# A change to a kernel

A Trainium2 kernel in Tile. Each change is traced through the code before it is run; then its result is given, and at the end why.

## The inputs

From the reference program:

~~~python
D_MODEL = 1024
BATCH = 1
SEQ = 512
DEPTH = 2
SB_HEADS = 4
SB_DIM = 64
DIFF_HEADS = 4
DIFF_QK_DIM = 64
DIFF_V_DIM = 2 * DIFF_QK_DIM
MLA_HEADS = 4
MLA_NOPE = 64
MLA_ROPE = 32
MLA_V = 64
MLA_Q_RANK = 256
MLA_KV_RANK = 128
MIX_WIDTH = SB_HEADS * SB_DIM + DIFF_HEADS * DIFF_V_DIM + MLA_HEADS * MLA_V
W_IN_SPLITS = (
    SB_HEADS * SB_DIM,
    SB_HEADS * SB_DIM,
    SB_HEADS * SB_DIM,
    DIFF_HEADS * 2 * DIFF_QK_DIM,
    DIFF_HEADS * 2 * DIFF_QK_DIM,
    DIFF_HEADS * DIFF_V_DIM,
    MLA_Q_RANK,
    MLA_KV_RANK,
    MLA_ROPE,
)
W_IN_COLS = sum(W_IN_SPLITS)
D_FF = 2816
PLE_DIM = 256
ROPE_THETA = 500000.0
PARTIAL_ROT = DIFF_QK_DIM // 4
Q_BLOCK = 128
EPS = 1e-6
kernel_name = 'hybrid_sb_diff_mla_macaron_trunk'
_drawn_inputs = setup_inputs
def setup_inputs(seed: int = 0) -> dict:
    key = jax.random.key(seed)
    ks = jax.random.split(key, 32)
    f32 = jnp.float32
    def w(k, shape, fan_in):
        return jax.random.normal(k, shape, f32) * (fan_in ** -0.5)
    def gain(k, shape):
        return 1.0 + 0.02 * jax.random.normal(k, shape, f32)
    L, D = DEPTH, D_MODEL
    return {
        'x': jax.random.normal(ks[0], (BATCH, SEQ, D), f32),
        'p': jax.random.normal(ks[1], (DEPTH, BATCH, SEQ, PLE_DIM), f32),
        'positions': jnp.broadcast_to(jnp.arange(SEQ, dtype=jnp.int32), (BATCH, SEQ)),
        'norm_ffn1': gain(ks[2], (L, D)),
        'w_ffn1_gu': w(ks[3], (L, D, 2 * D_FF), D),
        'w_ffn1_down': w(ks[4], (L, D_FF, D), D_FF),
        'norm_mix': gain(ks[5], (L, D)),
        'w_in': w(ks[6], (L, D, W_IN_COLS), D),
        'mla_q_norm': gain(ks[7], (L, MLA_Q_RANK)),
        'mla_w_uq': w(ks[8], (L, MLA_Q_RANK, MLA_HEADS * (MLA_NOPE + MLA_ROPE)), MLA_Q_RANK),
        'mla_kv_norm': gain(ks[9], (L, MLA_KV_RANK)),
        'mla_w_ukv': w(ks[10], (L, MLA_KV_RANK, MLA_HEADS * (MLA_NOPE + MLA_V)), MLA_KV_RANK),
        'diff_lambda_q1': 0.1 * jax.random.normal(ks[11], (L, DIFF_QK_DIM), f32),
        'diff_lambda_k1': 0.1 * jax.random.normal(ks[12], (L, DIFF_QK_DIM), f32),
        'diff_lambda_q2': 0.1 * jax.random.normal(ks[13], (L, DIFF_QK_DIM), f32),
        'diff_lambda_k2': 0.1 * jax.random.normal(ks[14], (L, DIFF_QK_DIM), f32),
        'diff_subln': gain(ks[15], (L, DIFF_V_DIM)),
        'w_out': w(ks[16], (L, MIX_WIDTH, D), MIX_WIDTH),
        'norm_ffn2': gain(ks[17], (L, D)),
        'w_ffn2_gu': w(ks[18], (L, D, 2 * D_FF), D),
        'w_ffn2_down': w(ks[19], (L, D_FF, D), D_FF),
        'norm_ple': gain(ks[20], (L, D)),
        'w_ple_gate': w(ks[21], (L, D, D), D),
        'w_ple_proj': w(ks[22], (L, PLE_DIM, D), PLE_DIM),
        'norm_final': gain(ks[23], (D,)),
    }
def setup_inputs(seed=0):
    import zlib
    import numpy as np
    out = dict(_drawn_inputs(seed))
    spreads = {}
    factors = {'norm_ffn1': 4.646,
     'mla_q_norm': 8.0,
     'mla_kv_norm': 8.0,
     'diff_subln': 15.041,
     'norm_ffn2': 6.753,
     'norm_ple': 64.0,
     'norm_final': 8.46}
    for name, (base, spread) in spreads.items():
        noise = np.random.default_rng([zlib.crc32(name.encode()), seed]).standard_normal(out[name].shape)
        drawn = base * np.exp(spread * noise) if base else spread * noise
        out[name] = __import__('jax').numpy.asarray(drawn.astype(out[name].dtype))
    for name, factor in factors.items():
        out[name] = (out[name] * factor).astype(out[name].dtype)
    return out
~~~

## The kernel

This version passes the check below. Parts that the changes do not touch are left out, as marked.

~~~python
import math
import numpy as np
import concourse.bass as bass
import concourse.bacc as bacc
import concourse.tile as tile
from concourse import mybir
from concourse.bass_utils import run_bass_kernel_spmd
F32 = mybir.dt.float32
F32R = mybir.dt.float32r
I32 = mybir.dt.int32
AF = mybir.ActivationFunctionType
ALU = mybir.AluOpType
AX = mybir.AxisListType
PSUM = bass.MemoryType.PSUM
P = 128
S = 512
D = 1024
KD = D // P
# ... lines 19 to 22 left out
EPS = 1e-6
NEG = -1.0e30
# ... lines 25 to 32 left out
def _chunk_plan():
    plan = []
    def ffn(n):
        for lo, hi in HALVES:
            for j in range(lo, hi):
                plan.append((('g', n, j), KD * P))
                plan.append((('v', n, j), KD * P))
            for m in range(KD):
                plan.append((('dn', n, lo, m, 0), 6 * P))
                plan.append((('dn', n, lo, m, 1), 5 * P))
    ffn(1)
    for c in range(4):
        plan.append((('in', c * P), KD * P))
    for k0, k1 in ((0, 3), (3, 6), (6, 8)):
        plan.append((('sv', k0, k1), (k1 - k0) * 288))
# ... lines 48 to 66 stand in the diff
PLAN = _chunk_plan()
WCOLS = sum(c for _, c in PLAN)
def _layer_weights(z, l):
    def kt(w):
        return w.reshape(-1, P, w.shape[1]).transpose(1, 0, 2)
    gu = {1: kt(z['w_ffn1_gu'][l]), 2: kt(z['w_ffn2_gu'][l])}
    dn = {1: kt(z['w_ffn1_down'][l]), 2: kt(z['w_ffn2_down'][l])}
    win, wout = kt(z['w_in'][l]), kt(z['w_out'][l])
    pp, pg = kt(z['w_ple_proj'][l]), kt(z['w_ple_gate'][l])
    uq = z['mla_w_uq'][l].reshape(256, 4, 96)
    uq = kt(np.concatenate([uq[:, :, :64].reshape(256, 256), uq[:, :, 64:].reshape(256, 128)], axis=1))
    ukv = z['mla_w_ukv'][l].reshape(P, 4, 128)
    ukv = np.concatenate([ukv[:, :, :64].reshape(P, 256), ukv[:, :, 64:].reshape(P, 256)], axis=1)
    sv = np.concatenate([win[:, :, 512:768], win[:, :, 2688:2720]], axis=2)
    parts = []
    for key, cols in PLAN:
# ... lines 83 to 86 left out
        elif t == 'dn':
            _, n, lo, m, half = key
            k0, k1 = (lo, lo + 6) if half == 0 else (lo + 6, lo + 11)
# ... lines 90 to 100 left out
        elif t == 'out':
            _, k0, k1, m0, m1 = key
# ... lines 103 to 120 left out
def _constants():
# ... lines 122 to 134 left out
    m_strict = np.where(k > q, 0.0, NEG).astype(np.float32)[:, :P]
# ... lines 136 to 149 left out
def _pieces(v, n):
    out = []
    for i in range(n):
        if i == n - 1:
            out.append(float(np.float32(v)))
        else:
            e = math.floor(math.log2(abs(v))) - 11
            p = math.floor(v / 2.0 ** e) * 2.0 ** e
# ... lines 158 to 171 stand in the diff
        self.offs, o = [], 0
        for l in range(depth):
            o = 0
            for _, cols in PLAN:
                self.offs.append(o)
                o += P * cols
        self.loaded, self.next_load, self.next_use = {}, 0, 0
    def t2(self, shape=(P, S), dt=F32, name='t2'):
        return self.temps.tile(list(shape), dt, name=name, tag='t2')
# ... lines 181 to 188 stand in the diff
        nc = self.nc
        l, key, cols = self.chunks[i]
        raw = self.wp.tile([P, cols], F32, name='raw', tag='raw')
        o = self.offs[i]
        nc.sync.dma_start(out=raw, in_=self.a['wts'][l, o:o + P * cols].rearrange('(p c) -> p c', p=P))
        hi = self.wp.tile([P, cols], F32R, name='whi', tag='whi')
        lo = self.wp.tile([P, cols], F32R, name='wlo', tag='wlo')
        nc.scalar.copy(out=hi, in_=raw)
        nc.vector.tensor_tensor(out=lo, in0=raw, in1=hi.bitcast(F32), op=ALU.subtract)
        self.loaded[i] = (hi, lo)
    def weights(self, l, key, ahead=2):
        i = self.next_use
        assert self.chunks[i][:2] == (l, key), (self.chunks[i], l, key)
        while self.next_load <= min(i + ahead, len(self.chunks) - 1):
            self._load(self.next_load)
            self.next_load += 1
        self.next_use += 1
        return self.loaded.pop(i)
    def mm3(self, ps, wh, wl, xh, xl, start, stop):
        mm = self.nc.tensor.matmul
        mm(ps, wh, xh, start=start, stop=False)
        mm(ps, wh, xl, start=False, stop=False)
        mm(ps, wl, xh, start=False, stop=stop)
    def split(self, hi, lo, src, scale=None):
        nc = self.nc
        if scale is None:
            nc.scalar.copy(out=hi, in_=src)
            nc.vector.tensor_tensor(out=lo, in0=src, in1=hi.bitcast(F32), op=ALU.subtract)
        else:
            nc.scalar.activation(hi, src, AF.Copy, scale=scale)
            nc.vector.scalar_tensor_tensor(lo, src, scale, hi.bitcast(F32), op0=ALU.mult, op1=ALU.subtract)
    def colsum(self, ss):
        h, l = self.t2(dt=F32R, name='ssh'), self.t2(dt=F32R, name='ssl')
        self.split(h, l, ss)
        ps = self.bank('sum')
        self.nc.tensor.matmul(ps, self.ones_r, h, start=True, stop=False)
        self.nc.tensor.matmul(ps, self.ones_r, l, start=False, stop=True)
# ... lines 226 to 241 stand in the diff
        for t in tiles:
            sq = self.t2(name='sq')
            nc.scalar.activation(sq, t, AF.Square)
            if ss is None:
                ss = sq
            else:
                n = self.t2(name='ss')
                nc.vector.tensor_tensor(out=n, in0=ss, in1=sq, op=ALU.add)
                ss = n
        return ss
    def norm_rstd(self):
        return self.rsqrt(self.colsum(self.sumsq(self.res)), D)
# ... lines 254 to 256 left out
    def operand(self, name, l, r=None):
        xs = []
        for q in range(2):
            xh, xl = self.quad(name='xh'), self.quad(name='xl')
            for i in range(4):
                k = 4 * q + i
                src = self.res[k]
                if r is not None:
                    src = self.t2(name='u')
                    self.nc.vector.tensor_tensor(out=src, in0=self.res[k], in1=r, op=ALU.mult)
                self.split(xh[:, i], xl[:, i], src, self.gain(name, l, k))
                xs.append((xh[:, i], xl[:, i]))
        return xs
    def setup(self):
        nc, a = self.nc, self.a
        self.res = [self.const.tile([P, S], F32, name=f'res{k}') for k in range(KD)]
        for k in range(KD):
            nc.sync.dma_start(out=self.res[k], in_=a['xT'][k * P:(k + 1) * P, :])
        cst = self.const.tile([P, 8 + P + P + S], F32, name='cst')
        nc.scalar.dma_start(out=cst, in_=a['cst'])
        self.gains = self.const.tile([P, NG], F32, name='gains')
        nc.scalar.dma_start(out=self.gains, in_=a['gains'])
        self.cc = cst[:, 0:8]
# ... lines 280 to 289 stand in the diff
        nc.gpsimd.dma_start(out=posi, in_=a['pos'].broadcast_to([P, S]))
        pos = self.t2(name='pos')
        nc.vector.tensor_copy(pos, posi)
        tabs = []
        for c in (0, 4):
            s, co = self.sincos(pos, self.cc[:, c:c + 1])
            st = self.const.tile([P, S], F32, name=f'sin{c}')
            nc.vector.tensor_scalar(st, s, self.cc[:, c + 1:c + 2], None, op0=ALU.mult)
            ct = self.const.tile([P, S], F32, name=f'cos{c}')
# ... lines 299 to 303 left out
        self.rope_d, self.rope_m = tabs
# ... lines 305 to 308 left out
        lam = self.const.tile([P, self.depth], F32, name='lam')
        lv = self.t2((P, DEPTH * 4 * 64), name='lv')
        nc.gpsimd.dma_start(out=lv, in_=a['lam'].broadcast_to([P, DEPTH * 4 * 64]))
        lv = lv.rearrange('p (l f d) -> p l f d', l=DEPTH, f=4)
        pr = self.t2((P, DEPTH, 2, 64), name='lpr')
        for i in range(2):
# ... lines 315 to 320 stand in the diff
            li = 0.8 - 0.6 * math.exp(-0.3 * l)
            nc.vector.tensor_tensor(out=lam[:, l:l + 1], in0=dot[:, 2 * l:2 * l + 1],
                                    in1=dot[:, 2 * l + 1:2 * l + 2], op=ALU.subtract)
            nc.vector.tensor_scalar(lam[:, l:l + 1], lam[:, l:l + 1], li, None, op0=ALU.add)
            nc.vector.tensor_scalar(self.sub_gain[:, l:l + 1], self.gain('diff_subln', l, 0), 1.0 - li, None,
                                    op0=ALU.mult)
        self.lam = lam
    def sincos(self, pos, inv):
# ... lines 329 to 334 left out
        for scale in (2.0 ** 11, 1.0):
# ... lines 336 to 338 left out
            for i, c in enumerate(pc):
                if i < 2:
                    v.scalar_tensor_tensor(r, n, -c, r, op0=ALU.mult, op1=ALU.add)
                elif first:
                    v.tensor_scalar(lo, n, -c, None, op0=ALU.mult)
                    first = False
                else:
                    v.scalar_tensor_tensor(lo, n, -c, lo, op0=ALU.mult, op1=ALU.add)
        v.tensor_tensor(out=r, in0=r, in1=lo, op=ALU.add)
# ... lines 348 to 353 stand in the diff
        nc.scalar.activation(c, t, AF.Sin)
        return s, c
    def ffn(self, l, n, hook=None):
        nc = self.nc
        x = self.operand(f'norm_ffn{n}', l)
        r = self.norm_rstd()
        for half, (lo, hi) in enumerate(HALVES):
# ... lines 361 to 365 left out
            for j in range(lo, hi):
                banks = []
                for t in 'gv':
                    wh, wl = self.weights(l, (t, n, j))
                    ps = self.bank(t)
                    for k in range(KD):
                        c = slice(k * P, (k + 1) * P)
                        self.mm3(ps, wh[:, c], wl[:, c], x[k][0], x[k][1], k == 0, k == KD - 1)
# ... lines 374 to 379 stand in the diff
                self.split(hid[j - lo][0], hid[j - lo][1], v)
                if hook and half == 0 and j == lo + 2:
                    hook()
            for m in range(KD):
                ps = self.bank('dn')
                k = 0
                for part in range(2):
                    wh, wl = self.weights(l, ('dn', n, lo, m, part))
                    for i in range(6 - part):
                        c = slice(i * P, (i + 1) * P)
# ... lines 390 to 402 stand in the diff
            wh, wl = self.weights(l, key)
            for k in range(key[1], key[2]):
                c = slice((k - key[1]) * n, (k - key[1] + 1) * n)
                for t in range(4):
                    ts = slice(t * P, (t + 1) * P)
                    xh, xl = x[k][0][:, ts], x[k][1][:, ts]
                    mm = self.nc.tensor.matmul
                    mm(banks[t][:, 0:n], xh, wh[:, c], start=k == 0, stop=False)
# ... lines 411 to 435 stand in the diff
        self.nc.tensor.matmul(o, qs[:, q0:q0 + P], khh[:, q0:], start=True, stop=False)
        self.nc.tensor.matmul(o, qs[:, q0:q0 + P], kll[:, q0:], start=False, stop=True)
        return o
    def transposed(self, at, qt, a):
        nb = 4 - qt
        ps = self.bank('tr')
        for b in range(nb):
            self.nc.tensor.transpose(ps[:, b * P:(b + 1) * P], a[:, b * P:(b + 1) * P], self.ident)
        src = ps[:, 0:nb * P].rearrange('p (b q) -> p b q', b=nb)
        sl = (slice(None), slice(qt, 4), slice(qt * P, (qt + 1) * P))
        self.split(at[0][sl], at[1][sl], src)
    def av_stacked(self, at, v):
        ps = self.bank('av')
        for kt in (3, 2, 1, 0):
            n = (kt + 1) * P
            for i in range(2):
                self.nc.tensor.matmul(ps[:, 0:n], v(kt), at[i][:, kt, 0:n], start=kt == 3 and i == 0,
                                      stop=kt == 0 and i == 1)
        return ps
    def fold(self, ps, m, rows):
        t = self.t2(name='fold')
        self.nc.scalar.copy(out=t[0:64], in_=ps[64:128])
        self.nc.vector.tensor_tensor(out=m[rows], in0=ps[0:64], in1=t[0:64], op=ALU.add)
    def new_at(self):
        return self.quad(name='ath'), self.quad(name='atl')
    def v_stack(self, vs, t, src):
        s = src.rearrange('p (h d) -> p h d', h=4)
        self.split(vs[:, t, :, 0:64], vs[:, t, :, 64:128], s)
    def rotate(self, t, tabs, groups, half, n=P):
        nc = self.nc
        sw = self.sw[self.nsw % 2]
        self.nsw += 1
        for g in groups:
            nc.gpsimd.dma_start(out=sw[g:g + half], in_=t[g + half:g + 2 * half])
            nc.gpsimd.dma_start(out=sw[g + half:g + 2 * half], in_=t[g:g + half])
        c, s = self.t2(name='rc'), self.t2(name='rs')
        nc.vector.tensor_tensor(out=c[0:n], in0=t[0:n], in1=tabs[0][0:n], op=ALU.mult)
        nc.vector.tensor_tensor(out=s[0:n], in0=sw[0:n], in1=tabs[1][0:n], op=ALU.mult)
        nc.vector.tensor_tensor(out=c[0:n], in0=c[0:n], in1=s[0:n], op=ALU.add)
        return c
    def softmax_part(self, ps, n, scale):
        nc = self.nc
        z, e = self.t2(name='z'), self.t2(name='e')
        nm, sm, r = self.sm(name='nm'), self.sm(name='sum'), self.sm(name='rec')
        nc.vector.tensor_tensor_reduce(out=z[:, 0:n], in0=ps, in1=self.m_incl[:, 0:n], scale=-scale, scalar=3.0e38,
                                       op0=ALU.add, op1=ALU.min, accum_out=nm)
# ... lines 482 to 569 stand in the diff
            ch, cl = self.t2(dt=F32R, name='ch'), self.t2(dt=F32R, name='cl')
# ... lines 571 to 583 stand in the diff
                ps = self.rotate(t, self.rope_m, (0, 32, 64, 96), 16)
# ... lines 585 to 649 stand in the diff
            wh, wl = self.weights(l, ('out', k0, k1, m0, m0 + step))
            for m in range(m0, m0 + step):
                ps = self.bank('wo')
                for k in range(k0, k1):
# ... lines 654 to 670 stand in the diff
                ps = self.bank('pp')
                for k in range(2):
# ... lines 673 to 680 stand in the diff
            wh, wl = self.weights(l, ('pg', m))
            ps = self.bank('pg')
            for k in range(KD):
                c = slice(k * P, (k + 1) * P)
# ... lines 685 to 690 stand in the diff
    def final(self):
        nc = self.nc
        r = self.norm_rstd()
        for k in range(KD):
            t = self.t2(name='fin')
            nc.vector.scalar_tensor_tensor(t, self.res[k], self.gain('norm_final', 0, k), r, op0=ALU.mult,
                                           op1=ALU.mult)
            nc.sync.dma_start(out=self.out[k * P:(k + 1) * P, :], in_=t)
    def run(self):
# ... lines 700 to 708 stand in the diff
    with ExitStack() as ctx:
        Body(tc, ctx, a, out, depth).run()
def kernel(**inputs):
# ... lines 712 to 714 left out
    aps = {k: nc.dram_tensor(f'in_{k}', v.shape, mybir.dt.from_np(v.dtype), kind='ExternalInput').ap()
           for k, v in arrays.items()}
    out = nc.dram_tensor('out', (D, S), F32, kind='ExternalOutput').ap()
# ... lines 718 to 721 left out
~~~

## The check

Each version is built for the chip and then run in the instruction-level simulator with its race detector on. The run must end, and the outputs must be finite and agree with the reference within bounds. A version can fail by a data race, a semaphore race, a deadlock, NaN or inf, wrong values, a read of memory that it has not written, or a refusal by the build. The simulator fills memory that was never written with NaN and refuses most reads of bytes that still belong to an earlier tile. Tile gives a tile its slot at its first write; tiles of one tag take their slots in the order in which the code first writes them, while other ready work may be reordered; a deadlock over slots is found when the kernel is built. The race detector takes semaphore waits and drains, with what follows from them, as order. Queue order serves between TensorE's matmuls and transposes, except in the row-tile case below; on another engine it does not order a compute instruction's write after an earlier compute instruction's read, whatever the distance. It also counts as data races, when nothing orders them, two engines on one PSUM bank and 32-partition quadrant, reads included; two matmuls from different row tiles of one tiling mode into one bank and quadrant; and two Pool instructions in which different Q7 cores both read or both write the same 16 partitions, the cores being counted from each operand's start partition. A wait on an engine's compute instruction covers its earlier compute instructions. Most reads of SBUF or PSUM bytes last written under another tensor's name are refused, padding included.

## Change 1, to the kernel above

~~~diff
--- before.py
+++ after.py
@@ -48,19 +48,21 @@
     for k0 in range(0, KD, 2):
         plan.append((('dv', k0, k0 + 2), 2 * 512))
     for h in range(4):
+        if h == 1:
+            for c in range(3):
+                plan.append((('in', 2304 + c * P), KD * P))
         plan.append((('in', 768 + h * P), KD * P))
         plan.append((('in', 1280 + h * P), KD * P))
-    for c in range(3):
-        plan.append((('in', 2304 + c * P), KD * P))
-    plan.append((('uq',), 2 * 384))
-    plan.append((('ukv',), 512))
+        if h == 1:
+            plan.append((('uq',), 2 * 384))
+            plan.append((('ukv',), 512))
+    for m in range(0, KD, 4):
+        plan.append((('pp', m, m + 4), 2 * 4 * P))
     for k0, k1 in ((0, 2), (2, 6), (6, 8)):
         step = 8 // (k1 - k0)
         for m in range(0, KD, step):
             plan.append((('out', k0, k1, m, m + step), 1024))
     ffn(2)
-    for m in range(0, KD, 4):
-        plan.append((('pp', m, m + 4), 2 * 4 * P))
     for m in range(KD):
         plan.append((('pg', m), KD * P))
     return plan
@@ -158,14 +160,42 @@
             out.append(p)
             v -= p
     return out
+MM = 0.2133
+FILL = {'sb': 2.6, 'df': 2.7, 'ml': 1.6}
+LAG = 1
+class Feeder:
+    def __init__(self, gen):
+        self.gen, self.debt, self.end = gen, 0.0, False
+    def step(self):
+        try:
+            y = next(self.gen)
+        except StopIteration:
+            self.end = True
+            return None
+        return y
+    def run(self, us):
+        self.debt += us
+        while self.debt > 0 and not self.end:
+            y = self.step()
+            if y is None:
+                self.debt = 0.0
+                return
+            self.debt -= y
+    def until(self, ready):
+        while not ready() and not self.end:
+            y = self.step()
+            assert y is not None or self.end
+            self.debt -= y or 0.0
+        self.debt = max(self.debt, -5.0)
 class Body:
     def __init__(self, tc, ctx, a, out, depth=DEPTH):
         self.tc, self.nc, self.a, self.out, self.depth = tc, tc.nc, a, out, depth
         pool = lambda name, bufs, **kw: ctx.enter_context(tc.tile_pool(name=name, bufs=bufs, **kw))
         self.const = pool('const', 1)
-        self.wp = pool('wp', 3)
+        self.wp = pool('wp', 2)
         self.quads = pool('quads', 10)
-        self.temps = pool('temps', 27)
+        self.temps = pool('temps', 35)
+        self.act_set = None
         self.small = pool('small', 24)
         self.ps = pool('ps', 8, space=PSUM)
         self.chunks = [(l, key, cols) for l in range(depth) for key, cols in PLAN]
@@ -181,8 +211,11 @@
     def quad(self, shape=(P, 4, S), dt=F32R, name='q8'):
         return self.quads.tile(list(shape), dt, name=name, tag='q8')
     def sm(self, w=1, name='sm'):
-        return self.small.tile([P, w], F32, name=name, tag='sm', padded_shape=None) if False else \
-            self.small.tile([P, w], F32, name=name, tag='sm')
+        return self.small.tile([P, w], F32, name=name, tag='sm')
+    def table(self, name):
+        if self.act_set != name:
+            self.act_set = name
+            self.tc.keep_in_program_order(self.nc.scalar.preload_act_table_set(name))
     def bank(self, name='bank'):
         return self.ps.tile([P, S], F32, name=name, tag='bank')
     def _load(self, i):
@@ -226,16 +259,16 @@
         return ps
     def rsqrt(self, ps, n):
         nc = self.nc
+        self.table('natural_log_exp_and_others')
         x, y, t = self.t2(name='rx'), self.t2(name='ry'), self.t2(name='rt')
-        nc.vector.tensor_scalar(x, ps, 1.0 / n, EPS, op0=ALU.mult, op1=ALU.add)
+        nc.scalar.activation(x, ps, AF.Identity, scale=1.0 / n, bias=self.eps)
         nc.scalar.activation(y, x, AF.Ln)
         nc.scalar.activation(y, y, AF.Exp, scale=-0.5)
-        nc.vector.tensor_tensor(out=t, in0=y, in1=y, op=ALU.mult)
+        nc.scalar.activation(t, y, AF.Square)
         nc.vector.tensor_tensor(out=t, in0=t, in1=x, op=ALU.mult)
         nc.vector.tensor_scalar(t, t, -0.5, 1.5, op0=ALU.mult, op1=ALU.add)
-        r = self.t2(name='R')
-        nc.vector.tensor_tensor(out=r, in0=y, in1=t, op=ALU.mult)
-        return r
+        nc.vector.tensor_tensor(out=x, in0=y, in1=t, op=ALU.mult)
+        return x
     def sumsq(self, tiles):
         nc = self.nc
         ss = None
@@ -280,10 +313,12 @@
         self.ident = cst[:, 8:8 + P]
         self.m_strict = cst[:, 8 + P:8 + 2 * P]
         self.m_incl = cst[:, 8 + 2 * P:]
-        self.ones = self.const.tile([P, S], F32, name='ones')
-        nc.vector.memset(self.ones, 1.0)
+        self.eps = self.const.tile([P, 1], F32, name='eps')
+        nc.vector.memset(self.eps, EPS)
+        ones = self.t2(name='ones')
+        nc.vector.memset(ones, 1.0)
         self.ones_r = self.const.tile([P, P], F32R, name='ones_r')
-        nc.vector.tensor_copy(self.ones_r, self.ones[:, 0:P])
+        nc.vector.tensor_copy(self.ones_r, ones[:, 0:P])
     def setup_late(self):
         nc, a = self.nc, self.a
         posi = self.t2(dt=I32, name='posi')
@@ -315,6 +350,7 @@
             nc.vector.tensor_tensor(out=pr[:, :, i], in0=lv[:, :, 2 * i], in1=lv[:, :, 2 * i + 1], op=ALU.mult)
         dot = self.sm(DEPTH * 2, name='ldot')
         nc.vector.tensor_reduce(out=dot, in_=pr.rearrange('p l f d -> p (l f) d'), axis=AX.X, op=ALU.add)
+        self.table('natural_log_exp_and_others')
         nc.scalar.activation(dot, dot, AF.Exp)
         self.sub_gain = self.const.tile([P, self.depth], F32, name='sub_gain')
         for l in range(self.depth):
@@ -348,6 +384,7 @@
         lim = 3.1415925
         v.tensor_scalar(r, r, -lim, lim, op0=ALU.max, op1=ALU.min)
         s, c = self.t2(name='sin'), self.t2(name='cos')
+        self.table('silu_and_others')
         nc.scalar.activation(s, r, AF.Sin)
         nc.scalar.activation(t, r, AF.Abs)
         v.tensor_scalar(t, t, -1.0, math.pi / 2.0, op0=ALU.mult, op1=ALU.add)
@@ -374,6 +411,7 @@
                     banks.append(ps)
                 g, s, v = self.t2(name='g'), self.t2(name='s'), self.t2(name='v')
                 nc.vector.tensor_tensor(out=g, in0=banks[0], in1=r, op=ALU.mult)
+                self.table('silu_and_others')
                 nc.scalar.activation(s, g, AF.Silu)
                 nc.vector.tensor_tensor(out=v, in0=banks[1], in1=r, op=ALU.mult)
                 nc.vector.tensor_tensor(out=v, in0=v, in1=s, op=ALU.mult)
@@ -390,13 +428,14 @@
                         self.mm3(ps, wh[:, c], wl[:, c], hid[k][0], hid[k][1], k == 0, k == 10)
                         k += 1
                 nc.vector.scalar_tensor_tensor(self.res[m], ps, 0.5, self.res[m], op0=ALU.mult, op1=ALU.add)
-    def proj_t(self, l, key, x):
+    def proj_t(self, l, key, x, box):
         wh, wl = self.weights(l, key)
         ps = self.bank('pt')
         for k in range(KD):
             c = slice(k * P, (k + 1) * P)
             self.mm3(ps, wh[:, c], wl[:, c], x[k][0], x[k][1], k == 0, k == KD - 1)
-        return ps
+            yield 3 * MM
+        box.append(ps)
     def proj_n(self, l, keys, x, n):
         banks = [self.bank('pn') for _ in range(4)]
         for key in keys:
@@ -411,25 +450,33 @@
                     mm(banks[t][:, 0:n], xh, wl[:, c], start=False, stop=False)
                     mm(banks[t][:, 0:n], xl, wh[:, c], start=False, stop=k == KD - 1)
         return banks
-    def stacks(self, q, k):
-        nc = self.nc
-        qh, ql, kh, kl = (self.t2(dt=F32R, name=n) for n in ('qh', 'ql', 'kh', 'kl'))
+    def stack_q(self, q):
+        qh, ql = self.t2(dt=F32R, name='qh'), self.t2(dt=F32R, name='ql')
         self.split(qh, ql, q)
-        self.split(kh, kl, k)
         out = []
         for h in range(2):
             rows = slice(64 * h, 64 * h + 64)
-            qs, khh, kll = (self.t2(dt=F32R, name=n) for n in ('qs', 'khh', 'kll'))
-            d = nc.gpsimd.dma_start
-            d(out=qs[0:64], in_=qh[rows])
-            d(out=qs[64:128], in_=ql[rows])
-            for i in (slice(0, 64), slice(64, 128)):
-                d(out=khh[i], in_=kh[rows])
-                d(out=kll[i], in_=kl[rows])
-            out.append((qs, khh, kll))
+            qs = self.t2(dt=F32R, name='qs')
+            self.nc.gpsimd.dma_start(out=qs[0:64], in_=qh[rows])
+            self.nc.gpsimd.dma_start(out=qs[64:128], in_=ql[rows])
+            out.append(qs)
+        return out
+    def stack_k(self, k):
+        parts = self.t2(dt=F32R, name='kh'), self.t2(dt=F32R, name='kl')
+        self.split(parts[0], parts[1], k)
+        out = []
+        for h in range(2):
+            rows = slice(64 * h, 64 * h + 64)
+            dup = []
+            for p in parts:
+                t = self.t2(dt=F32R, name='kdup')
+                self.nc.gpsimd.dma_start(out=t[0:64], in_=p[rows])
+                self.nc.gpsimd.dma_start(out=t[64:128], in_=p[rows])
+                dup.append(t)
+            out.append(dup)
         return out
     def scores(self, st, qt):
-        qs, khh, kll = st
+        qs, (khh, kll) = st
         ps = self.bank('sc')
         q0 = qt * P
         o = ps[:, 0:S - q0]
@@ -482,88 +529,20 @@
         nc.scalar.activation(e[:, 0:n], z[:, 0:n], AF.Exp, scale=-1.0, bias=nm, accum_out=sm)
         nc.vector.reciprocal(r, sm)
         return e, r
-    def mixing(self, l):
-        nc = self.nc
-        xr = self.operand('norm_mix', l)
-        r = self.norm_rstd()
-        x = self.operand('norm_mix', l, r)
-        qk = []
-        for c in range(4):
-            ps = self.proj_t(l, ('in', c * P), xr)
-            t = self.t2(name='sbqk')
-            nc.vector.tensor_tensor(out=t, in0=ps, in1=r, op=ALU.mult)
-            qk.append(t)
-        sb = self.stacks(qk[0], qk[2]) + self.stacks(qk[1], qk[3])
-        vs = self.quad((P, 4, 4, P), name='vs')
-        pe = self.sm4(name='pe')
-        banks = self.proj_n(l, [('sv', 0, 3), ('sv', 3, 6), ('sv', 6, 8)], x, 288)
-        for t in range(4):
-            self.v_stack(vs, t, banks[t][:, 0:256])
-            nc.scalar.copy(out=pe[:, t], in_=banks[t][:, 256:288])
-        dvh, dvl = self.quad(name='dvh'), self.quad(name='dvl')
-        banks = self.proj_n(l, [('dv', k, k + 2) for k in range(0, KD, 2)], x, 512)
-        for t in range(4):
-            self.split(dvh[:, t], dvl[:, t], banks[t])
-        mixed = {}
-        for pair in range(2):
-            m = self.t2(name='mixa')
-            for i in range(2):
-                h = 2 * pair + i
-                at = self.new_at()
-                for qt in (3, 2, 1, 0):
-                    n = S - qt * P
-                    z = self.scores(sb[h], qt)
-                    nc.vector.tensor_tensor(out=z[:, 0:P], in0=z[:, 0:P], in1=self.m_strict, op=ALU.add)
-                    keep, beta, e = self.t2(name='keep'), self.t2(name='beta'), self.t2(name='run')
-                    nc.scalar.activation(keep[:, 0:n], z, AF.Sigmoid, scale=-0.125)
-                    nc.scalar.activation(beta[:, 0:n], z, AF.Sigmoid, scale=0.125)
-                    nc.vector.memset(e[:, 0:1], 1.0)
-                    nc.vector.tensor_tensor_scan(e[:, 1:n], keep[:, 0:n - 1], self.ones[:, 0:n - 1], 1.0,
-                                                 ALU.mult, ALU.mult)
-                    nc.vector.tensor_tensor(out=beta[:, 0:n], in0=beta[:, 0:n], in1=e[:, 0:n], op=ALU.mult)
-                    self.transposed(at, qt, beta)
-                ps = self.av_stacked(at, lambda kt: vs[:, kt, h])
-                self.fold(ps, m, slice(64 * i, 64 * i + 64))
-            mh, ml = self.t2(dt=F32R, name='mh'), self.t2(dt=F32R, name='ml')
-            self.split(mh, ml, m)
-            mixed[pair] = (mh, ml)
-        for h in range(4):
-            qk = []
-            for c in (768, 1280):
-                ps = self.proj_t(l, ('in', c + h * P), x)
-                t = self.t2(name='dqk')
-                nc.scalar.copy(out=t, in_=ps)
-                qk.append(self.rotate(t, self.rope_d, (0, 64), 8))
-            st = self.stacks(*qk)
-            at = self.new_at()
-            for qt in (3, 2, 1, 0):
-                n = S - qt * P
-                (e0, r0), (e1, r1) = (self.softmax_part(self.scores(st[c], qt), n, 0.125) for c in range(2))
-                nc.vector.tensor_scalar(e1[:, 0:n], e1[:, 0:n], r1, self.lam[:, l:l + 1], op0=ALU.mult, op1=ALU.mult)
-                nc.vector.scalar_tensor_tensor(e0[:, 0:n], e0[:, 0:n], r0, e1[:, 0:n], op0=ALU.mult,
-                                               op1=ALU.subtract)
-                self.transposed(at, qt, e0)
-            ps = self.bank('dav')
-            for kt in (3, 2, 1, 0):
-                n = (kt + 1) * P
-                c = slice(h * P, (h + 1) * P)
-                self.mm3(ps[:, 0:n], dvh[:, kt, c], dvl[:, kt, c], at[0][:, kt, 0:n], at[1][:, kt, 0:n],
-                         kt == 3, kt == 0)
-            o = self.t2(name='do')
-            nc.scalar.copy(out=o, in_=ps)
-            rr = self.rsqrt(self.colsum(self.sumsq([o])), P)
-            nc.vector.tensor_tensor(out=o, in0=o, in1=rr, op=ALU.mult)
-            mh, ml = self.t2(dt=F32R, name='mh'), self.t2(dt=F32R, name='ml')
-            self.split(mh, ml, o, self.sub_gain[:, l:l + 1])
-            mixed[2 + h] = (mh, ml)
+    def latents(self, l, x, st):
+        nc = self.nc
         cq, cn = [], []
         for c in range(3):
-            ps = self.proj_t(l, ('in', 2304 + c * P), x)
+            box = []
+            yield from self.proj_t(l, ('in', 2304 + c * P), x, box)
             t = self.t2(name='lat')
-            nc.scalar.copy(out=t, in_=ps)
+            nc.scalar.copy(out=t, in_=box[0])
             cq.append(t)
-        rq = self.rsqrt(self.colsum(self.sumsq(cq[0:2])), 256)
-        rk = self.rsqrt(self.colsum(self.sumsq(cq[2:3])), 128)
+        sums = [self.sumsq(cq[0:2]), self.sumsq(cq[2:3])]
+        st['lat in'] = True
+        yield 'norms'
+        rq = self.rsqrt(self.colsum(sums[0]), 256)
+        rk = self.rsqrt(self.colsum(sums[1]), 128)
         for c in range(3):
             t = cq[c]
             nc.vector.tensor_tensor(out=t, in0=t, in1=(rq, rk)[c // 2], op=ALU.mult)
@@ -571,13 +550,24 @@
             g = self.gain('mla_q_norm', l, c) if c < 2 else self.gain('mla_kv_norm', l, 0)
             self.split(ch, cl, t, g)
             cn.append((ch, cl))
+        yield 4 * MM
+        ps = self.bank('kpe')
+        for t in range(4):
+            nc.tensor.transpose(ps[0:32, t * P:(t + 1) * P], st['pe'][:, t], self.ident)
+        t = self.t2(name='kpe')
+        nc.scalar.copy(out=t[0:32], in_=ps[0:32])
+        kr = self.rotate(t, self.rope_m, (0,), 16, 32)
+        krh, krl = self.t2(dt=F32R, name='krh'), self.t2(dt=F32R, name='krl')
+        self.split(krh[0:32], krl[0:32], kr[0:32])
+        yield 2 * MM
+        yield 'norms done'
+        wq, wk = self.weights(l, ('uq',)), self.weights(l, ('ukv',))
         qp, kp = [], []
-        wh, wl = self.weights(l, ('uq',))
-        for m in range(3):
+        for m in (2, 0, 1):
             ps = self.bank('uq')
             for k in range(2):
                 c = slice(k * 384 + m * P, k * 384 + (m + 1) * P)
-                self.mm3(ps, wh[:, c], wl[:, c], cn[k][0], cn[k][1], k == 0, k == 1)
+                self.mm3(ps, wq[0][:, c], wq[1][:, c], cn[k][0], cn[k][1], k == 0, k == 1)
             if m == 2:
                 t = self.t2(name='qpe')
                 nc.scalar.copy(out=t, in_=ps)
@@ -585,65 +575,47 @@
             th, tl = self.t2(dt=F32R, name='uqh'), self.t2(dt=F32R, name='uql')
             self.split(th, tl, ps)
             qp.append((th, tl))
-        wh, wl = self.weights(l, ('ukv',))
+            yield 6 * MM
         for m in range(2):
             ps = self.bank('uk')
             c = slice(m * P, (m + 1) * P)
-            self.mm3(ps, wh[:, c], wl[:, c], cn[2][0], cn[2][1], True, True)
+            self.mm3(ps, wk[0][:, c], wk[1][:, c], cn[2][0], cn[2][1], True, True)
             th, tl = self.t2(dt=F32R, name='ukh'), self.t2(dt=F32R, name='ukl')
             self.split(th, tl, ps)
             kp.append((th, tl))
-        vm = self.quad((P, 4, 4, P), name='vm')
+            yield 3 * MM
+        st['vm'] = self.quad((P, 4, 4, P), name='vm')
         for t in range(4):
             ps = self.bank('uv')
             ts = slice(t * P, (t + 1) * P)
             mm = nc.tensor.matmul
-            mm(ps[:, 0:256], cn[2][0][:, ts], wh[:, 256:512], start=True, stop=False)
-            mm(ps[:, 0:256], cn[2][0][:, ts], wl[:, 256:512], start=False, stop=False)
-            mm(ps[:, 0:256], cn[2][1][:, ts], wh[:, 256:512], start=False, stop=True)
-            self.v_stack(vm, t, ps[:, 0:256])
-        ps = self.bank('kpe')
-        for t in range(4):
-            nc.tensor.transpose(ps[0:32, t * P:(t + 1) * P], pe[:, t], self.ident)
-        t = self.t2(name='kpe')
-        nc.scalar.copy(out=t[0:32], in_=ps[0:32])
-        kr = self.rotate(t, self.rope_m, (0,), 16, 32)
-        krh, krl = self.t2(dt=F32R, name='krh'), self.t2(dt=F32R, name='krl')
-        self.split(krh[0:32], krl[0:32], kr[0:32])
-        self.out_proj(l, 0, 2, mixed)
-        for pair in range(2):
-            m = self.t2(name='mixc')
-            for i in range(2):
-                h = 2 * pair + i
-                ops = []
-                for part in range(2):
-                    q, k = self.t2(dt=F32R, name='q96'), self.t2(dt=F32R, name='k96')
-                    d = nc.gpsimd.dma_start
-                    d(out=q[0:64], in_=qp[pair][part][64 * i:64 * i + 64])
-                    d(out=q[64:96], in_=qp[2][part][32 * h:32 * h + 32])
-                    d(out=k[0:64], in_=kp[pair][part][64 * i:64 * i + 64])
-                    d(out=k[64:96], in_=(krh, krl)[part][0:32])
-                    ops.append((q, k))
-                at = self.new_at()
-                for qt in (3, 2, 1, 0):
-                    q0 = qt * P
-                    n = S - q0
-                    ps = self.bank('msc')[:, 0:n]
-                    (qh, kh), (ql, kl) = ops
-                    qs = slice(q0, q0 + P)
-                    self.mm3(ps, qh[0:96, qs], ql[0:96, qs], kh[0:96, q0:], kl[0:96, q0:], True, True)
-                    e, rc = self.softmax_part(ps, n, 96.0 ** -0.5)
-                    nc.vector.tensor_scalar(e[:, 0:n], e[:, 0:n], rc, None, op0=ALU.mult)
-                    self.transposed(at, qt, e)
-                ps = self.av_stacked(at, lambda kt: vm[:, kt, h])
-                self.fold(ps, m, slice(64 * i, 64 * i + 64))
-            mh, ml = self.t2(dt=F32R, name='mh'), self.t2(dt=F32R, name='ml')
-            self.split(mh, ml, m)
-            mixed[6 + pair] = (mh, ml)
-        self.out_proj(l, 2, 6, mixed)
-        self.out_proj(l, 6, 8, mixed)
-    def sm4(self, name):
-        return self.temps.tile([P, 4, 32], F32, name=name, tag='t2')
+            mm(ps[:, 0:256], cn[2][0][:, ts], wk[0][:, 256:512], start=True, stop=False)
+            mm(ps[:, 0:256], cn[2][0][:, ts], wk[1][:, 256:512], start=False, stop=False)
+            mm(ps[:, 0:256], cn[2][1][:, ts], wk[0][:, 256:512], start=False, stop=True)
+            self.v_stack(st['vm'], t, ps[:, 0:256])
+            yield 1.5 * MM
+        st['lat'] = (qp[1], qp[2], qp[0], kp[0], kp[1], (krh, krl))
+    def latent_ops(self, h, lat):
+        ops = []
+        rows = slice(64 * (h % 2), 64 * (h % 2) + 64)
+        for part in range(2):
+            q, k = self.t2(dt=F32R, name='q96'), self.t2(dt=F32R, name='k96')
+            d = self.nc.gpsimd.dma_start
+            d(out=q[0:64], in_=lat[h // 2][part][rows])
+            d(out=q[64:96], in_=lat[2][part][32 * h:32 * h + 32])
+            d(out=k[0:64], in_=lat[3 + h // 2][part][rows])
+            d(out=k[64:96], in_=lat[5][part][0:32])
+            ops.append((q, k))
+        return ops
+    def diff_qk(self, l, h, x, st):
+        out = []
+        for c, stack in ((768, self.stack_q), (1280, self.stack_k)):
+            box = []
+            yield from self.proj_t(l, ('in', c + h * P), x, box)
+            t = self.t2(name='dqk')
+            self.nc.scalar.copy(out=t, in_=box[0])
+            out.append(stack(self.rotate(t, self.rope_d, (0, 64), 8)))
+        st['diff', h] = list(zip(*out))
     def out_proj(self, l, k0, k1, mixed):
         step = 8 // (k1 - k0)
         for m0 in range(0, KD, step):
@@ -654,17 +626,17 @@
                     o = ((k - k0) * step + m - m0) * P
                     c = slice(o, o + P)
                     self.mm3(ps, wh[:, c], wl[:, c], mixed[k][0], mixed[k][1], k == k0, k == k1 - 1)
+                    yield 3 * MM
                 self.nc.vector.tensor_tensor(out=self.res[m], in0=ps, in1=self.res[m], op=ALU.add)
-    def ple(self, l):
-        nc = self.nc
+    def ple_proj(self, l, st):
         pin = []
         for k in range(2):
             t = self.t2(name='pin')
-            nc.gpsimd.dma_start(out=t, in_=self.a['pT'][l, k * P:(k + 1) * P, :])
+            self.nc.gpsimd.dma_start(out=t, in_=self.a['pT'][l, k * P:(k + 1) * P, :])
             ph, pl = self.t2(dt=F32R, name='ph'), self.t2(dt=F32R, name='pl')
             self.split(ph, pl, t)
             pin.append((ph, pl))
-        proj = []
+        st['ple'] = []
         for m0 in range(0, KD, 4):
             wh, wl = self.weights(l, ('pp', m0, m0 + 4))
             for m in range(4):
@@ -673,8 +645,173 @@
                     c = slice((k * 4 + m) * P, (k * 4 + m + 1) * P)
                     self.mm3(ps, wh[:, c], wl[:, c], pin[k][0], pin[k][1], k == 0, k == 1)
                 t = self.t2(name='ppj')
-                nc.scalar.copy(out=t, in_=ps)
-                proj.append(t)
+                self.nc.scalar.copy(out=t, in_=ps)
+                st['ple'].append(t)
+                yield 6 * MM
+    def sb_stage(self, st, h, qt):
+        nc = self.nc
+        n = S - qt * P
+        self.table('sigmoid_and_others')
+        z = self.scores(st['sb'][h], qt)
+        nc.vector.tensor_tensor(out=z[:, 0:P], in0=z[:, 0:P], in1=self.m_strict, op=ALU.add)
+        run, beta = self.t2(name='run'), self.t2(name='beta')
+        run, beta = run[:, 0:n], beta[:, 0:n]
+        nc.scalar.activation(run, z, AF.Sigmoid, scale=-0.125)
+        nc.scalar.activation(beta, z, AF.Sigmoid, scale=0.125)
+        nc.vector.tensor_tensor_scan(run, run, run, 1.0, ALU.mult, ALU.min)
+        nc.vector.tensor_tensor(out=beta[:, 1:n], in0=beta[:, 1:n], in1=run[:, 0:n - 1], op=ALU.mult)
+        return beta
+    def sb_finish(self, st, h, at):
+        ps = self.av_stacked(at, lambda kt: st['vs'][:, kt, h])
+        self.join_heads(st, h, ps, 0)
+    def join_heads(self, st, h, ps, tile0):
+        if h % 2 == 0:
+            st['m'] = self.t2(name='m')
+        self.fold(ps, st['m'], slice(64 * (h % 2), 64 * (h % 2) + 64))
+        if h % 2 == 1:
+            mh, ml = self.t2(dt=F32R, name='mh'), self.t2(dt=F32R, name='ml')
+            self.split(mh, ml, st['m'])
+            st['mixed'][tile0 + h // 2] = (mh, ml)
+    def diff_stage(self, st, l, h, qt):
+        nc = self.nc
+        n = S - qt * P
+        self.table('natural_log_exp_and_others')
+        (e0, r0), (e1, r1) = (self.softmax_part(self.scores(st['diff', h][c], qt), n, 0.125) for c in range(2))
+        rl = self.sm(name='rl')
+        nc.vector.tensor_tensor(out=rl, in0=r1, in1=self.lam[:, l:l + 1], op=ALU.mult)
+        nc.scalar.activation(e1[:, 0:n], e1[:, 0:n], AF.Copy, scale=rl)
+        nc.vector.scalar_tensor_tensor(e0[:, 0:n], e0[:, 0:n], r0, e1[:, 0:n], op0=ALU.mult, op1=ALU.subtract)
+        return e0[:, 0:n]
+    def diff_finish(self, st, l, h, at):
+        nc = self.nc
+        ps = self.bank('dav')
+        for kt in (3, 2, 1, 0):
+            n = (kt + 1) * P
+            c = slice(h * P, (h + 1) * P)
+            self.mm3(ps[:, 0:n], st['dv'][0][:, kt, c], st['dv'][1][:, kt, c], at[0][:, kt, 0:n], at[1][:, kt, 0:n],
+                     kt == 3, kt == 0)
+        o = self.t2(name='do')
+        nc.scalar.copy(out=o, in_=ps)
+        ss = self.sumsq([o])
+        def rest():
+            rr = self.rsqrt(self.colsum(ss), P)
+            nc.vector.tensor_tensor(out=o, in0=o, in1=rr, op=ALU.mult)
+            mh, ml = self.t2(dt=F32R, name='mh'), self.t2(dt=F32R, name='ml')
+            self.split(mh, ml, o, self.sub_gain[:, l:l + 1])
+            st['mixed'][2 + h] = (mh, ml)
+        return rest
+    def mla_stage(self, st, h, qt):
+        nc = self.nc
+        self.table('natural_log_exp_and_others')
+        if qt == 3:
+            st['ops'] = self.latent_ops(h, st['lat'])
+        q0 = qt * P
+        n = S - q0
+        ps = self.bank('msc')[:, 0:n]
+        (qh, kh), (ql, kl) = st['ops']
+        qs = slice(q0, q0 + P)
+        self.mm3(ps, qh[0:96, qs], ql[0:96, qs], kh[0:96, q0:], kl[0:96, q0:], True, True)
+        e, rc = self.softmax_part(ps, n, 96.0 ** -0.5)
+        nc.scalar.activation(e[:, 0:n], e[:, 0:n], AF.Copy, scale=rc)
+        return e[:, 0:n]
+    def mla_finish(self, st, h, at):
+        ps = self.av_stacked(at, lambda kt: st['vm'][:, kt, h])
+        self.join_heads(st, h, ps, 6)
+    def mixing(self, l):
+        nc = self.nc
+        st = {'mixed': {}}
+        xr = self.operand('norm_mix', l)
+        r = self.norm_rstd()
+        x = self.operand('norm_mix', l, r)
+        qs, ks = [], []
+        for c in range(4):
+            box = []
+            for _ in self.proj_t(l, ('in', c * P), xr, box):
+                pass
+            t = self.t2(name='sbqk')
+            nc.vector.tensor_tensor(out=t, in0=box[0], in1=r, op=ALU.mult)
+            if c < 2:
+                qs += self.stack_q(t)
+            else:
+                ks += self.stack_k(t)
+        st['sb'] = list(zip(qs, ks))
+        vs = st['vs'] = self.quad((P, 4, 4, P), name='vs')
+        pe = st['pe'] = self.temps.tile([P, 4, 32], F32, name='pe', tag='t2')
+        banks = self.proj_n(l, [('sv', 0, 3), ('sv', 3, 6), ('sv', 6, 8)], x, 288)
+        for t in range(4):
+            self.v_stack(vs, t, banks[t][:, 0:256])
+            nc.scalar.copy(out=pe[:, t], in_=banks[t][:, 256:288])
+        st['dv'] = self.quad(name='dvh'), self.quad(name='dvl')
+        banks = self.proj_n(l, [('dv', k, k + 2) for k in range(0, KD, 2)], x, 512)
+        for t in range(4):
+            self.split(st['dv'][0][:, t], st['dv'][1][:, t], banks[t])
+        def fill():
+            yield from self.diff_qk(l, 0, x, st)
+            for y in self.latents(l, x, st):
+                if y == 'norms':
+                    yield from self.diff_qk(l, 1, x, st)
+                    while not st.get('sb done'):
+                        yield None
+                elif not isinstance(y, str):
+                    yield y
+            yield from self.diff_qk(l, 2, x, st)
+            yield from self.diff_qk(l, 3, x, st)
+            yield from self.ple_proj(l, st)
+            for k0, k1 in ((0, 2), (2, 6)):
+                while any(k not in st['mixed'] for k in range(k0, k1)):
+                    yield None
+                yield from self.out_proj(l, k0, k1, st['mixed'])
+        feed = Feeder(fill())
+        stages = [('sb', h, qt) for h in range(4) for qt in (3, 2, 1, 0)]
+        stages += [('df', h, qt) for h in range(4) for qt in (3, 2, 1, 0)]
+        stages += [('ml', h, qt) for h in range(4) for qt in (3, 2, 1, 0)]
+        pending, later, ats = [], [], {}
+        def finish(kind, h, qt, a):
+            if qt == 3:
+                ats[kind, h] = self.quad(name='ath'), self.quad(name='atl')
+            at = ats[kind, h]
+            self.transposed(at, qt, a)
+            if qt == 0:
+                later.append((kind, h, at))
+        def values():
+            while later:
+                kind, h, at = later.pop(0)
+                if kind == 'sb':
+                    self.sb_finish(st, h, at)
+                    if h == 3:
+                        st['sb done'] = True
+                elif kind == 'df':
+                    rests.append(self.diff_finish(st, l, h, at))
+                else:
+                    self.mla_finish(st, h, at)
+        rests = []
+        for kind, h, qt in stages:
+            if kind == 'sb':
+                a = self.sb_stage(st, h, qt)
+            elif kind == 'df':
+                feed.until(lambda: ('diff', h) in st)
+                a = self.diff_stage(st, l, h, qt)
+            else:
+                feed.until(lambda: 'lat' in st)
+                a = self.mla_stage(st, h, qt)
+            pending.append((kind, h, qt, a))
+            feed.run(FILL[kind])
+            values()
+            if len(pending) > LAG:
+                finish(*pending.pop(0))
+            while rests:
+                rests.pop(0)()
+        while pending:
+            finish(*pending.pop(0))
+            feed.run(1.0)
+        feed.run(2.0)
+        values()
+        feed.until(lambda: False)
+        for _ in self.out_proj(l, 6, 8, st['mixed']):
+            pass
+        return st['ple']
+    def ple(self, l, proj):
+        nc = self.nc
         x = self.operand('norm_ple', l)
         r = self.norm_rstd()
         for m in range(KD):
@@ -685,6 +822,7 @@
                 self.mm3(ps, wh[:, c], wl[:, c], x[k][0], x[k][1], k == 0, k == KD - 1)
             t = self.t2(name='gate')
             nc.vector.tensor_tensor(out=t, in0=ps, in1=r, op=ALU.mult)
+            self.table('sigmoid_and_others')
             nc.scalar.activation(t, t, AF.Sigmoid)
             nc.vector.tensor_tensor(out=t, in0=t, in1=proj[m], op=ALU.mult)
             nc.vector.tensor_tensor(out=self.res[m], in0=t, in1=self.res[m], op=ALU.add)
@@ -700,9 +838,9 @@
         self.setup()
         for l in range(self.depth):
             self.ffn(l, 1, hook=self.setup_late if l == 0 else None)
-            self.mixing(l)
+            proj = self.mixing(l)
             self.ffn(l, 2)
-            self.ple(l)
+            self.ple(l, proj)
         self.final()
 def body(tc, a, out, depth=DEPTH):
     from contextlib import ExitStack
~~~

### Trace

1. Hunks, in order.
- `_chunk_plan`: latent `in`, `uq`, `ukv` chunks move round head 1; `pp` moves ahead of `out`.
- `Feeder` added; `wp` bufs 3 to 2, `temps` 27 to 35.
- `table` preloads an activation set; `sm` tidied.
- `rsqrt`: ScalarE Identity with bias `eps`, Square; result goes into `x`.
- `setup`: `ones` leaves `const` for a `t2`; `eps` added.
- `table` calls in `setup_late`, `sincos`, `ffn`.
- `proj_t` becomes a generator; `stacks` splits into `stack_q`, `stack_k`.
- `latents`, `diff_qk`, `out_proj`, `ple_proj`: generators on tags `t2`, `q8`, `bank`, `raw`/`whi`/`wlo`; `latent_ops` is a plain function.
- Stage functions: in-place scan, new `rl`, scaling on ScalarE, deferred `rest`.
- `mixing` interleaves stages with `fill`; `ple` takes `proj`.

2. Does chunk use match the plan? `fill` takes `in` 768, 1280 (head 0); 2304, 2432, 2560; 896, 1408 (head 1); `uq`, `ukv`; heads 2, 3; `pp` twice; `out` (0,2), (2,6); then (6,8). The plan gives the same order, so the assert in `weights` holds.

3. Does `ahead=2` fit two slots? `weights(i)` traces the load of chunk i+2 before the matmuls of chunk i. With `wp` at 2, `whi` of chunk i+2 needs the slot of chunk i, which is released when the matmuls of i end. In `ffn` those matmuls need chunk i, a `bank` tile and `x` or, for `dn`, `hid`. Other ready work may be reordered, so a chunk consumed alone frees its slot and the prefetch merely starts later. No cycle in `ffn`.

4. The pair `wq, wk = self.weights(l, ('uq',)), self.weights(l, ('ukv',))`. Call `uq` i. Chunks i and i+1 hold both slots; i+2 waits for the readers of `wq`, i+3 for those of `wk`. The `wq` matmuls need `cn`, fresh `bank` tiles and `t2` tiles written later in the trace; none depends on i+2, since `diff_qk` for head 2 is traced after all of `latents`. `whi` order i, i+1, i+2, i+3 can be met, so two slots suffice.

5. Could a held chunk wait on something behind a blocked load? `proj_t` yields mid-accumulation while holding one bank and one chunk. Interleaved stages take other `bank` tiles and use no weights. Each `bank()` is a whole 2 KiB tile, so an open group never shares a bank with a `start=True` of a stage. Live banks in a diff stage: one open `pt`, two `sc`, one `tr`, `dav`, `sum`: six of eight.

6. SBUF per partition. `wp`: 3 tags x 2 x 4096 = 24576 B (largest chunk 1024 columns), 12288 less than before. `temps`: 35 x 2048 = 71680, 16384 more. `const` loses 2048 for `ones`, gains a padded `eps`. Net growth is about 2 KiB. `quads` 81920; the larger printed `const` tiles are `res` 16384, `cst` 3104, four tables 8192, `ones_r` 512; with the above that is 206368 B. The width of `gains` and the `sw` tiles are not printed, so the total cannot be formed; two `sw` tiles of 2048 would give 210464 against about 212992. Space is tight and stays open.

7. `q8` slots, 10. At the start: `xr` 4, `x` 4, `vs`: 9. `xr` dies after the four projections; `dvh`, `dvl` give 7. With `at` pairs: `values()` runs before `finish`, so head h's `av_stacked` is traced in the stage after its last `finish`, just before head h+1's pair is created. `x` 4 + `vs` + `dv` 2 + `at` 2 = 9. `vm` is written only after `sb done`, when `vs` is dead: 9 again. Fits.

8. `t2` during stick-breaking, 35 slots. Long-lived: `qs` 4, `kdup` 8, `pe` 1 = 13. Fill at 2.6 per stage against 0.64 per yield: `diff_qk` 0 costs 10.2 (4 stages), latents 15.4 (to stage 10), `diff_qk` 1 to stage 14. Head-0 stacks add 6; each finished sb head frees 3. Near stage 13: sb 3 to 6, `pe`, diff0 6, `cq` 3, `sums` 2, diff1 up to 6 plus temporaries 4, `mixed` 2, `m`, `run`, two `beta`: about 32 at most. At stage 4: 13 + 6 + temporaries 4 + stage 4 = 27. Under 35.

9. `t2` in the diff phase. After `sb done` (set in `values()` of stage df 0,qt=2): diff0 6, diff1 6, `mixed` 4, `cn` 6, `kr` 2, `qp` 6, `kp` 4 sum to 34 if all coexist. Timing: the rest of `latents` costs 4+2+18+6+6 = 36 MM = 7.7, three stages, ending about df 1,qt=3. `qp` is complete after 24 MM = 5.1, around df 0,qt=0, where diff0's last scores are traced. `cn[0]`, `cn[1]` (4) die after the last `uq` matmul, before `kp`. Peak long-lived before that: 6+6+4+6+2+4 = 28, plus `z`, `e` pairs 4, pending `e0` 1, split targets 2: 35, and `z` tiles die quickly. Tight, but stage temporaries drain without fill work.

10. Later: `lat` 12, `mixed` up to 12, `ple` 8. Fill timing: `diff_qk` 2 and 3 cost 20.5, ending near df 3,qt=3, forced by `feed.until`. Then `ple_proj` runs in df 3: `lat` 12, diff3 6, `mixed` 4+6 = 10, `pin` 4, `ppj` growing. That is 32 before any `ppj`; 8 `ppj` cost 10.2, four stages, so they are written while diff3 is still read.

11. Following that. The `pp` second chunk needs `pin` until m=7. At stage df 3,qt=0 start: `lat` 12, diff3 6, `mixed` 10 (`mixed[4]` written by `rest` in df 3,qt=2), `pin` 4, `ppj` about 6 = 38, before `z`, `e`. Check of timing: `until(('diff',3))` precedes df 3,qt=3; if fill is exactly there, three `run(2.7)` give 8.1, less a debt down to -5, so 3 to 6 `ppj`. From stage 18, 11 runs of 2.7 = 29.7 exceed 7.7 + 20.5 = 28.2 by df 3,qt=3, so no debt: `ple_proj` has begun, and about 7 `ppj` precede df 3,qt=0.

12. Can any of these free early? `lat` is read in MLA stages, traced later. `mixed[0..1]` are freed by `out_proj` (0,2), whose chunks follow `pp` in `whi` order. `ppj` lives until `ple`. `t2` writes go in code order, so `z` of df 3,qt=0 comes after 7 `ppj`. Then live: 12 + 6 + 7 = 25, `pin` 4 and `mixed` 10. `pin` can die early: the m=7 matmuls need only a bank, but banks are also written in order, and that bank follows the stage's `sc` banks; these matmuls write PSUM without `z`, so they may run, freeing `pin`: 35. Diff3 dies once both `scores` run: 29. That relief arrives at qt=0 only.

13. Stage df 3,qt=1 then. Ahead of it: about 5 `ppj`, `lat` 12, diff3 6, `pin` 4, `mixed[0..3]` 8, `mixed[4]` 2: 37. Relief needs TensorE running ahead through banks: `sc` x2 (qt=1), `pp` x2, `tr`, `sc` x2 (qt=0) are seven banks, and earlier `pp` banks wait on `ppj` slots. At qt=2 the count is already 12+6+4+8+3 = 33 with `z`, `e` 4, pending `e0`, `o`, `ss`: 40. Blocking begins there; reaching qt=0's scores needs `sc` 2, `pp` 2, `dav`, `tr`, `sum`, then more than eight held banks. The cycle closes.

14. Remaining places. The scan gives (run x state) min run, the inclusive product since state ≤ 1; `beta[:, 1:n]` times `run[:, 0:n-1]` matches the old exclusive form. `lat` order (qp[1], qp[2], qp[0]) restores m = 0, 1, 2. `eps` is memset before `rsqrt`. Each `table` set holds its functions per the Trainium skill, ScalarE: Activation LUTs, except `silu_and_others`, which it does not list, and `Square`, which it names in no set. `z` is one PSUM tile, serialised by Tile.

15. Weighing. The `t2` count in diff head 3 exceeds 35 by hand, resting on fill timing with modest margin; space and table handling stay open. The forecast is a slot deadlock found at build.

Verdict before the run: it deadlocks (chance of passing: 36 in 100).

### Result

The version deadlocked.

~~~text
DeadlockException: Deadlock detected!
Tile whi_4816 (needed by I-4818, InstTensorCopy from kernel.py::229) is waiting for a slot of tag 'whi' (without tag= or offset=, a tile's tag is its name) of pool 'wp' (bufs=2); all of that tag's slots are held by whi_4537, whi_4644.
Tile raw_5052 (needed by I-5053, InstDMACopy from kernel.py::226) is waiting for a slot of tag 'raw' (without tag= or offset=, a tile's tag is its name) of pool 'wp' (bufs=2); all of that tag's slots are held by raw_4814, raw_4918.
Tile do_4756 (needed by I-4757, InstTensorCopy from kernel.py::694) is waiting for a slot of tag 't2' of pool 'temps' (bufs=35); all of that tag's slots are held by e_4703, kdup_4618, kdup_4621, kdup_4624, kdup_4627, krh_3934, krl_3935, mh_3545, mh_3835, mh_4198, mh_4478, ml_3546, ml_3836, ml_4199, ml_4479, ph_4632, ph_4638, pl_4633, pl_4639, ppj_4655, ppj_4690, ppj_4732, ppj_4741, qs_4529, qs_4532, ukh_4033, ukh_4073, ukl_4034, ukl_4074, uqh_3972, uqh_3983, uqh_4025, uql_3973, uql_3984, uql_4026.
If the tiles on a line above must be live at the same time, raise bufs= for their tag or give some of them another tag.
  line 856, in kernel: with tile.TileContext(nc) as tc:
~~~

## Trying a fix

Step 13 found it. The message's `t2` holders are its count at df 3, qt=2: twelve latent tiles, six `qs`/`kdup`, eight `mh`/`ml`, four `ph`/`pl`, four `ppj`, `e_4703`, in all 35, and `do_4756` is the 36th. `ple_proj` must run later.

~~~diff
--- before.py
+++ after.py
@@ -57,7 +57,8 @@
             plan.append((('uq',), 2 * 384))
             plan.append((('ukv',), 512))
-    for m in range(0, KD, 4):
-        plan.append((('pp', m, m + 4), 2 * 4 * P))
     for k0, k1 in ((0, 2), (2, 6), (6, 8)):
+        if k0 == 6:
+            for m in range(0, KD, 4):
+                plan.append((('pp', m, m + 4), 2 * 4 * P))
         step = 8 // (k1 - k0)
         for m in range(0, KD, step):
@@ -757,9 +758,9 @@
             yield from self.diff_qk(l, 2, x, st)
             yield from self.diff_qk(l, 3, x, st)
-            yield from self.ple_proj(l, st)
             for k0, k1 in ((0, 2), (2, 6)):
                 while any(k not in st['mixed'] for k in range(k0, k1)):
                     yield None
                 yield from self.out_proj(l, k0, k1, st['mixed'])
+            yield from self.ple_proj(l, st)
         feed = Feeder(fill())
         stages = [('sb', h, qt) for h in range(4) for qt in (3, 2, 1, 0)]
~~~

Without `pin` and `ppj`, diff head 3 keeps 26 to 28 long-lived tiles and peaks near 32 of 35. `out` (0,2) then frees four. `ple_proj` starts near the end of the MLA stages, when the latents and `mixed[2]` to `mixed[5]` are dead. Plan and use move together, so the assert holds. The eight `ppj` still cross the second `ffn`, whose `hid` lines are left out; that, the SBUF total and any race hidden so far are the risks. Chance of passing: 77 in 100.

The patched version passed the check.

The build and the run pass, so the order of `ple_proj` was the fault, and the patch cures it; it was not run on a chip. The cause equates the holders with step 13's count, but that was "40", with 3 `ppj` where the message has 4. The forecast's "peaks near 32" was not measured. Given up is the `ple_proj` filler under diff head 3; more `temps` slots would be another place, if SBUF allows.

## Why change 1 failed

The rule comes from the check's description: tiles of one tag are first written in code order, so a first write waits until one of the tag's slots is free, whatever is traced behind it. Before the change, `ph`, `pl` and `ppj` were made inside `ple`, after `mixing`, when the latent tiles and the `mixed` pairs were dead.

On a chip. The build stops while the instructions are being ordered, so no program exists and nothing reaches a chip.

The trace in hindsight. Step 13 decided it, with the right tag and stage; its closing link, "more than eight held banks", is unsupported, since the message lists no `bank` wait. The printed code gives the link by write order instead: the `sum` bank of head 2's `rest` needs `do`, and the banks that would read `e_4703`, the `qs`/`kdup` tiles and `ph`/`pl` for the last time are written after it.

- Step 8, "about 32 at most": the items listed sum to 34 with `sb` at 6, still under 35.
- Step 10, "32 before any `ppj`": `mixed` holds 8, so 30.
- Step 11, "11 runs … no debt": `sb done` is set after `feed.run`, so 10 runs give 27.0 < 28.2; "about 7 `ppj`" is 6, and step 12 carries the same 7.
- Step 13, "about 5 `ppj`" is 4; "12+6+4+8+3 = 33" is 34 when `do` is written.

Step 6 rested on left-out lines. The patched version keeps the pools, `wp` at 2 and the `table` calls, and passes, which settles the space and table doubts for this check.

To carry over. When a change interleaves filler work with stages on one shared pool tag, step the feeder's budget by hand and count the tag's live tiles at each first write. Count as held any tile whose reader sits behind the blocked write in another tag's write order.
